# A change to a kernel

A Trainium2 kernel in Tile. Each change is traced through the code before it is run; then its result is given, and at the end why.

## The inputs

From the reference program:

~~~python
D_MODEL = 1024
BATCH = 1
SEQ = 1024
DEPTH = 2
EPS = 1e-6
ROPE_THETA = 10000.0
MASK_VALUE = -1e30
DN_HEADS = 4
DN_DK = 128
DN_DV = 128
DN_CONV = 4
DN_CHUNK = 64
SC_CHANNELS = 512
SC_CONV = 3
HG_HEADS = 4
HG_DK = 128
HG_DV = 128
HG_CHUNK = 64
SWA_PATTERNS = ((128, 1), (512, 4), (2048, 16))
SWA_HEADS = 4
SWA_DH = 128
FFN_HIDDEN = -(-8 * D_MODEL // (3 * 256)) * 256
DN_W = DN_HEADS * DN_DK
DN_VW = DN_HEADS * DN_DV
AB_SPLITS = (2 * DN_W + DN_VW, DN_VW, DN_HEADS, DN_HEADS, SC_CHANNELS, SC_CHANNELS, SC_CHANNELS)
AB_IN = sum(AB_SPLITS)
AB_OUT = DN_VW + SC_CHANNELS
HG_W = HG_HEADS * HG_DK
HG_VW = HG_HEADS * HG_DV
SWA_W = len(SWA_PATTERNS) * SWA_HEADS * SWA_DH
CD_SPLITS = (HG_W, HG_W, HG_VW, HG_VW, SWA_W, SWA_W, SWA_W)
CD_IN = sum(CD_SPLITS)
CD_OUT = HG_VW + SWA_HEADS * SWA_DH
N_EVEN = (DEPTH + 1) // 2
N_ODD = DEPTH // 2
kernel_name = 'hybrid_deltanet_shortconv_hgrn2_dilated_swa'
_drawn_inputs = setup_inputs
def setup_inputs(seed: int = 0) -> dict:
    key = jax.random.key(seed)
    keys = iter(jax.random.split(key, 24))
    f32 = jnp.float32
    def dense(shape, fan_in):
        return jax.random.normal(next(keys), shape, f32) * (fan_in ** -0.5)
    def gain(shape):
        return 1.0 + 0.02 * jax.random.normal(next(keys), shape, f32)
    x = jax.random.normal(next(keys), (BATCH, SEQ, D_MODEL), f32)
    norm_mix_g = gain((DEPTH, D_MODEL))
    norm_ffn_g = gain((DEPTH, D_MODEL))
    norm_final_g = gain((D_MODEL,))
    ab_w_in = dense((N_EVEN, D_MODEL, AB_IN), D_MODEL)
    dn_conv_w = dense((N_EVEN, DN_CONV, 2 * DN_W + DN_VW), DN_CONV)
    dn_a_log = jnp.log(jax.random.uniform(next(keys), (N_EVEN, DN_HEADS), f32, 1.0, 16.0))
    dt = jnp.exp(jax.random.uniform(next(keys), (N_EVEN, DN_HEADS), f32, math.log(1e-3), math.log(1e-1)))
    dn_dt_bias = dt + jnp.log(-jnp.expm1(-dt))
    dn_norm_g = gain((N_EVEN, DN_DV))
    sc_conv_w = dense((N_EVEN, SC_CONV, SC_CHANNELS), SC_CONV)
    ab_w_out = dense((N_EVEN, AB_OUT, D_MODEL), AB_OUT)
    cd_w_in = dense((N_ODD, D_MODEL, CD_IN), D_MODEL)
    hg_lower_bounds = 0.1 * jax.random.normal(next(keys), (N_ODD, HG_W), f32)
    hg_norm_g = gain((N_ODD, HG_DV))
    cd_w_out = dense((N_ODD, CD_OUT, D_MODEL), CD_OUT)
    ffn_w_gate = dense((DEPTH, D_MODEL, FFN_HIDDEN), D_MODEL)
    ffn_w_up = dense((DEPTH, D_MODEL, FFN_HIDDEN), D_MODEL)
    ffn_w_down = dense((DEPTH, FFN_HIDDEN, D_MODEL), FFN_HIDDEN)
    return {'x': x, 'norm_mix_g': norm_mix_g, 'norm_ffn_g': norm_ffn_g, 'norm_final_g': norm_final_g,
            'ab_w_in': ab_w_in, 'dn_conv_w': dn_conv_w, 'dn_a_log': dn_a_log, 'dn_dt_bias': dn_dt_bias,
            'dn_norm_g': dn_norm_g, 'sc_conv_w': sc_conv_w, 'ab_w_out': ab_w_out,
            'cd_w_in': cd_w_in, 'hg_lower_bounds': hg_lower_bounds, 'hg_norm_g': hg_norm_g,
            'cd_w_out': cd_w_out, 'ffn_w_gate': ffn_w_gate, 'ffn_w_up': ffn_w_up, 'ffn_w_down': ffn_w_down}
def setup_inputs(seed=0):
    import zlib
    import numpy as np
    out = dict(_drawn_inputs(seed))
    spreads = {}
    factors = {'norm_ffn_g': 3.262, 'norm_final_g': 2.998, 'dn_norm_g': 7.178, 'hg_norm_g': 8.0}
    for name, (base, spread) in spreads.items():
        noise = np.random.default_rng([zlib.crc32(name.encode()), seed]).standard_normal(out[name].shape)
        drawn = base * np.exp(spread * noise) if base else spread * noise
        out[name] = jnp.asarray(drawn.astype(out[name].dtype))
    for name, factor in factors.items():
        out[name] = (out[name] * factor).astype(out[name].dtype)
    return out
~~~

## The kernel

This version passes the check below. Parts that the changes do not touch are left out, as marked.

~~~python
from contextlib import ExitStack
import numpy as np
import concourse.bass as bass
import concourse.tile as tile
from concourse import mybir
from concourse._compat import with_exitstack
F32 = mybir.dt.float32
F32R = mybir.dt.float32r
I32 = mybir.dt.int32
AF = mybir.ActivationFunctionType
ALU = mybir.AluOpType
PSUM = bass.MemoryType.PSUM
# ... lines 13 to 19 left out
HT = 512
# ... lines 21 to 41 left out
def hybrid_trunk_kernel(ctx: ExitStack, tc: tile.TileContext, x_t, w_all, w_down, w_ba, vecs, c_f, c_i, c_rope, out):
    nc = tc.nc
    V, S, G, T = nc.vector, nc.scalar, nc.gpsimd, nc.tensor
# ... lines 45 to 53 left out
    ring = ctx.enter_context(pool("ring", side="right"))
# ... lines 55 to 80 left out
        return ring.tile([P, 2, DM], F32R, tag="w", name="w", bufs=4)
# ... lines 82 to 85 left out
            raw = ring.tile([P, DM], F32, tag="raw", name="raw", bufs=2)
# ... lines 87 to 108 left out
    def proj(w, hn, order=range(KT), o=None, first=True, last=True, late=False):
# ... lines 110 to 114 left out
        return tuple(p.tile([P, KH, HT], F32R, tag="hn", name=name + "hl"[z], bufs=n) for z in range(2))
# ... lines 116 to 150 left out
        def sums(self, half, cols=ALL, ahead=0):
# ... lines 152 to 217 left out
    class Up:
        def __init__(self, layer, left):
# ... lines 220 to 225 left out
            self.x, self.y, self.z, self.u2, self.g1, self.c22 = {}, {}, {}, {}, {}, {}
# ... lines 227 to 230 left out
        def raw(self, kind, f, spare=False):
            t = self.left.tile([P, DM], F32, tag="spare", name="raw", bufs=1) if spare else \
                ring.tile([P, DM], F32, tag="raw", name="raw", bufs=2)
            dma(t, self.source(kind, f))
            return t
# ... lines 236 to 298 left out
        def p6(self, f, t2):
            self.prod(self.x[f], f, "s2", t2, first=False)
            s = self.u2[f] = self.kept(f < 3, "u2")
# ... lines 302 to 317 left out
        def end12(self, f, b22):
# ... lines 319 to 322 left out
            V.tensor_tensor(h, self.u2.pop(f), z, op=ADD)
# ... lines 324 to 430 left out
                return self.left.tile([P, DM], F32, tag="spare", name="raw", bufs=1)
# ... lines 432 to 434 left out
                return ring.tile([P, DM], F32, tag="raw", name="raw", bufs=2)
# ... lines 436 to 441 left out
                q = (p or hnp).tile([P, KH, HT], F32R, tag="hn", name="hidq", bufs=6 if p else 8)
# ... lines 443 to 478 left out
            weight(0)
            ask_w(spare())
            self.p5(f, t1, psg())
            operand(hx)
            operand(hx)
            self.p7(f, t3)
            self.add22(f)
            weight(1)
            self.combine(f - 1)
            self.ask(f)
            weight(2)
            x = self.bank = psu()
            for k in range(NF // 2):
                w, b = self.lead_w[k // 8], self.lead[k // 2]
                c = slice(k % 8 * P, k % 8 * P + P)
                mm3(x, [(w[:, 0, c], w[:, 1, c], b[:, k % 2, :], b[:, 2 + k % 2, :])], k == 0, k == NF // 2 - 1,
                    skip_group_check=True)
            self.end(f, t4, b22)
        def turn(self, tr, row, b11, b21, hx, close, left, right):
            def sub(eng, dst, x, y):
                eng.tensor_tensor(dst, x, y, op=SUB)
            xa = hx.tile([P, 2, DM], F32, tag="hn", name="xa", bufs=6)
            xu = hx.tile([P, 2, DM], F32R, tag="hn", name="xu", bufs=6)
            for i, kind in enumerate("gu"):
                dma(xa[:, i, :], self.source(kind, 1))
            ga, sa = xa[:, 0, :], xa[:, 1, :]
            w2 = self.raw("g", 2, True)
            u0, g0 = (ring.tile([P, DM], F32, tag="raw", name="raw", bufs=2) for _ in range(2))
            dma(g0, self.source("g", 0))
            dma(u0, self.source("u", 0))
            V.tensor_tensor(sa[:, HT:], sa[:, :HT], sa[:, HT:], op=ADD)
            sub(V, sa[:, :HT], sa[:, HT:], ga[:, :HT])
            split(xu[:, 0, :], xu[:, 1, :], sa)
            self.named(1, xu, "s2", "s1")
            self.part_a(0, g0)
            self.part_a(1, ga)
            self.part_a(2, w2)
            s = self.sums(g0, u0)
            sub(G, u0[:, :HT], g0[:, :HT], u0[:, :HT])
            sub(G, g0[:, HT:], g0[:, HT:], s[:, :HT])
            low = self.prepared(0, s, "s2", "s1")
            self.p1(0, b11)
            low()
            parts = tr.sums(1)
            y = self.y[0] = psg()
            self.prod(y, 0, "a12", b21, last=False, ks=(0,))
            dg = tr.inverse(*parts)
            self.prod(y, 0, "a12", b21, first=False, ks=(1, 2, 3))
            pb = tr.spread(dg)
            self.p1(1, b11)
            self.p2(1, b21, psg())
            self.p1(2, b11)
            self.p2(2, b21, psm())
            tr.short.close()
            self.snaps = left("snaps")
            (a0, b0), (a1, b1) = tr.h[0], tr.h[1]
            lo, hi = slice(0, 2), slice(2, 4)
            t1, b22 = quarter(name="t1"), quarter(name="b22")
            t2, t3, t4 = quarter(hx, "t2"), quarter(hx, "t3"), quarter(hx, "t4")
            self.t12 = t1, t2
            def comb(t, dst, x, y, between=lambda: None):
                for c in (lo, hi):
                    sub(V, dst[:, c, :], x[:, c, :], y[:, c, :])
                    high(t, dst, (c,))
                    if c is lo:
                        between()
            def high(t, src, cs=(lo, hi)):
                for c in cs:
                    S.copy(t[0][:, c, :], src[:, c, :])
            def rest(t, src):
                for c in (lo, hi):
                    sub(V, t[1][:, c, :], src[:, c, :], t[0][:, c, :].bitcast(F32))
            tr.scale(1, row, pb, (0,))
            g = [self.snap(0)]
            low = self.prepared(0, u0, "s3", "a22")
            s = self.left.tile([P, DM], F32, tag="s", name="ws", bufs=1)
            sub(G, s[:, HT:], ga[:, HT:], sa[:, :HT])
            tr.scale(1, row, pb, (1, 2, 3))
            comb(t1, a0, a1, a0)
            low()
# ... lines 559 to 572 stand in the diff
            high(b22, b1)
# ... lines 574 to 584 stand in the diff
            self.p6(2, t2)
            comb(t4, b0, b0, a0, low)
            rest(t4, b0)
            rest(b22, b1)
            close()
            self.right = right("up")
            us = [self.take()]
            self.block_load()
            self.first = [self.hidden()]
            self.p7(0, t3)
            self.add22(0)
            us.append(self.take())
# ... lines 597 to 602 stand in the diff
            low = self.prepared(1, s, None, "s4", us[0])
            low()
            low = self.prepared(2, u2, "s3", "a22", us[1])
            low()
            self.add11(2, g[2])
            self.part(2, w2, None, "s4")
            a, b = self.raw("g", 3), self.raw("u", 3)
            low = self.prepared(3, a, "a11", "a12")
            self.end(0, t4, b22)
            low()
            s = self.sums(a, b)
            self.w3 = a, b, s
            self.gate11(2)
            self.end(1, t4, b22)
            return b22, t3, t4
    class Local(Up):
        def __init__(self, left):
            self.left, self.n = left, 0
            self.qk = {k: dr.tile([2 if k[0] is not None else 4, P, T_LEN], F32, name=f"qk{i}")
                       for i, k in enumerate(PAIRS)}
            self.b12 = dr.tile([P, KH, HT], F32, name="b12")
            self.units = {f: {} for f in range(len(PAIRS) + 1)}
            self.x, self.y, self.z, self.u2, self.g1, self.c22 = {}, {}, {}, {}, {}, {}
            self.snaps = self.right = None
            self.adds, self.stores, self.decays = [], [], {}
        def source(self, kind, f):
            p, h = PAIRS[f]
            base = (4, 0) if p is None else (16 + p * 4, 28 + p * 4)
            return w_all[W_AT["cd", base["gu".index(kind)] + h]]
        def take(self):
            self.n += 1
            if self.n >= 9 and (self.n - 9) % 5 == 0:
                return self.right.tile([P, 2, DM], F32R, tag="w", name="w", bufs=1)
            return unit()
        def kept(self, left, name):
            return self.scratch(name)
        def out(self, f, i, half, tile):
            d = self.qk[PAIRS[f]][i, :, half * HT:(half + 1) * HT]
            self.stores.append(lambda: dma(d, tile))
        def flush(self):
            if self.stores:
                self.stores.pop(0)()
            if self.adds:
                self.adds.pop(0)()
        def turned(self, f):
            return PAIRS[f][0] is not None
        def silu2(self, f, half, d, x):
            th = self.right.tile([P, HT], F32, tag="sw", name="th", bufs=2)
            S.activation(th, x, AF.Tanh, scale=0.5)
            self.flush()
            def add():
                V.scalar_tensor_tensor(d, th, 1.0, x, op0=ADD, op1=MULT)
                self.out(f, 1, half, d)
            self.adds.append(add)
        def bounds(self):
            e, s2 = self.lbe[:, 0:4], self.lbe[:, 4:8]
            raw = vec[:, R_LB:R_LB + 4]
            V.tensor_tensor(e, raw, raw, op=SUB)
            S.activation(e, e, AF.Exp)
            V.reciprocal(s2, e)
            V.tensor_tensor(e, e, s2, op=MULT)
            V.tensor_tensor(self.lb, e, e, op=SUB)
            V.tensor_scalar(self.omlb, self.lb, -1.0, 1.0, op0=MULT, op1=ADD)
        def decay(self, f, step):
            u = f - 4
            if not 0 <= u < 8:
                return
            h, half = divmod(u, 2)
            d = self.qk[None, h][:, :, half * HT:(half + 1) * HT]
            if step == 0:
                x = self.scratch("dx")
                dma(x, d[0])
                self.decays[u] = [x]
                return
            x = self.decays[u][0]
            if step == 1:
                V.tensor_scalar(x, x, -44.0, None, op0=MAX)
            elif step == 2:
                S.activation(x, x, AF.Exp, scale=-1.0)
            elif step == 3:
# ... lines 683 to 759 left out
        def add12(self, f):
            h, z = self.u2.pop(f), self.z[f]
# ... lines 762 to 806 left out
                raws = [self.left.tile([P, DM], F32, tag="spare", name="raw", bufs=1),
                        ring.tile([P, DM], F32, tag="raw", name="raw", bufs=2)]
# ... lines 809 to 846 left out
                self.back = [ring.tile([P, DM], F32, tag="raw", name="raw", bufs=2) for _ in range(2)]
# ... lines 848 to 853 left out
        def early(self, hx):
            def sub(eng, dst, x, y):
                eng.tensor_tensor(dst, x, y, op=SUB)
            xa = hx.tile([P, 2, DM], F32, tag="hn", name="xa", bufs=6)
            xu = hx.tile([P, 2, DM], F32R, tag="hn", name="xu", bufs=6)
            u0, g0 = (ring.tile([P, DM], F32, tag="raw", name="raw", bufs=2) for _ in range(2))
# ... lines 860 to 863 left out
            w2 = self.raw("g", 2, True)
            ga, sa = xa[:, 0, :], xa[:, 1, :]
            self.part_a(0, g0)
            low1 = self.prepared(1, ga, "a11", "a12")
            V.tensor_tensor(sa[:, HT:], sa[:, :HT], sa[:, HT:], op=ADD)
            sub(V, sa[:, :HT], sa[:, HT:], ga[:, :HT])
            split(xu[:, 0, :], xu[:, 1, :], sa)
            self.named(1, xu, "s2", "s1")
            low2 = self.prepared(2, w2, "a11", "a12")
            s = self.sums(g0, u0)
            sub(G, u0[:, :HT], g0[:, :HT], u0[:, :HT])
            sub(G, g0[:, HT:], g0[:, HT:], s[:, :HT])
            low = self.prepared(0, s, "s2", "s1")
            self.begun = ga, sa, w2, u0, g0, (low1, low, low2)
        def turn(self, tr, row, b11, b21, hx, close, left, right):
            def sub(eng, dst, x, y):
                eng.tensor_tensor(dst, x, y, op=SUB)
            ga, sa, w2, u0, g0, lows = self.begun
# ... lines 882 to 902 left out
            def comb(t, dst, x, y, between=lambda: None):
                for c in (lo, hi):
                    sub(V, dst[:, c, :], x[:, c, :], y[:, c, :])
# ... lines 906 to 911 left out
            def rest(t, src):
                for c in (lo, hi):
                    sub(V, t[1][:, c, :], src[:, c, :], t[0][:, c, :].bitcast(F32))
            g = [self.snap(0)]
            low = self.prepared(0, u0, "s3", "a22")
            s = self.left.tile([P, DM], F32, tag="s", name="ws", bufs=1)
            sub(G, s[:, HT:], ga[:, HT:], sa[:, :HT])
# ... lines 919 to 923 left out
            low()
            u1 = self.raw("u", 1)
            tr.scale(1, row, pb, range(KH, KT))
            low = self.prepared(0, g0, None, "s4")
            low()
            u2 = self.raw("u", 2)
            sub(G, u1[:, :HT], ga[:, :HT], u1[:, :HT])
# ... lines 931 to 938 left out
            V.tensor_tensor(sa[:, HT:], u2[:, :HT], u2[:, HT:], op=ADD)
            sub(V, sa[:, :HT], sa[:, HT:], w2[:, :HT])
            low = self.prepared(2, sa, "s2", "s1")
            sub(G, w2[:, HT:], w2[:, HT:], sa[:, :HT])
            sub(G, u2[:, :HT], w2[:, :HT], u2[:, :HT])
            self.p6(0, t2)
            comb(t3, a1, b1, a1, low)
# ... lines 946 to 948 left out
            low = self.prepared(1, u1, "s3", "a22")
            self.p6(2, t2)
            comb(t4, b0, b0, a0, low)
# ... lines 952 to 970 left out
            low = self.prepared(1, s, None, "s4", us)
            low()
# ... lines 973 to 976 left out
            self.part(2, u2, "s3", "a22")
# ... lines 978 to 980 left out
            self.part(2, w2, None, "s4")
# ... lines 982 to 999 left out
            raw = ring.tile([P, DM], F32, tag="raw", name="raw", bufs=2)
# ... lines 1001 to 1006 left out
            q = p.tile([P, KH, HT], F32R, tag="hn", name="hidq", bufs=b)
# ... lines 1008 to 1136 left out
    def mixer_ab(hn, rb, hp, tr, first, later, second, close, wba, steps):
# ... lines 1138 to 1160 left out
        sums = psm()
# ... lines 1162 to 1200 left out
        os3.append(proj(wk(wvz, 0), hn[0], (0, 1), last=False))
        u, raw = later
# ... lines 1203 to 1205 left out
        proj(wk(wvz, 0), hn[0], (2,), os3[2], first=False, last=False)
        r = tr.inverse(*parts)
        proj(wk(wvz, 0), hn[0], (3, 4, 5), os3[2], first=False, last=False)
        pb = tr.spread(r)
        proj(wk(wvz, 0), hn[0], (6, 7), os3[2], first=False)
# ... lines 1211 to 1224 left out
        proj(wk(wqk, 1), hn[1], range(1, KT), early[1, 1], first=False)
# ... lines 1226 to 1228 left out
        with ExitStack() as es:
# ... lines 1230 to 1492 left out
            def delta(yd, xd, load_al, load_cx):
# ... lines 1494 to 1566 left out
                def values(c):
# ... lines 1568 to 1571 left out
                    u2 = None
                    if c < 7:
                        u2 = bt("u2", bufs=1)
                        V.tensor_tensor(u2, v4(pu), hb(sca["cu"][:, c, :]), op=MULT)
                    u = bt("u", bufs=1)
                    S.copy(u, v4(pu))
                    uu[c] = u, u2
                def state(c):
                    cx, sp_, u2 = cxs[c], sts[c], uu[c][1]
                    p2 = psm()
                    for h in range(4):
                        T.matmul(p2[:, h * P:(h + 1) * P], cx[:, h, 0:P], u2[:, h, :], start=True, stop=True)
# ... lines 1584 to 2132 left out
    w0, w1 = ((unit(), ring.tile([P, DM], F32, tag="raw", name="raw", bufs=2)) for _ in range(2))
# ... lines 2134 to 2141 left out
    hn = [[quarter(), quarter()] for _ in range(NH)]
# ... lines 2143 to 2147 left out
        V.scalar_tensor_tensor(lo, x, g, hi.bitcast(F32), op0=MULT, op1=SUB)
# ... lines 2149 to 2161 left out
        u, raw = unit(), ring.tile([P, DM], F32, tag="raw", name="raw", bufs=2)
# ... lines 2163 to 2186 left out
        u, raw = w
# ... lines 2188 to 2197 left out
    ring.tile([P, 24], F32, name="pad")
# ... lines 2199 to 2283 left out
        hn, residual = nxt, hd[1]
# ... lines 2285 to 2347 left out
~~~

## The check

Each version is built for the chip and then run in the instruction-level simulator with its race detector on. The run must end, and the outputs must be finite and agree with the reference within bounds. A version can fail by a data race, a semaphore race, a deadlock, NaN or inf, wrong values, a read of memory that it has not written, or a refusal by the build. The simulator fills memory that was never written with NaN and refuses most reads of bytes that still belong to an earlier tile. Tile gives a tile its slot at its first write; tiles of one tag take their slots in the order in which the code first writes them, while other ready work may be reordered; a deadlock over slots is found when the kernel is built.

## Change 1, to the kernel above

~~~diff
--- before.py
+++ after.py
@@ -559,14 +559,13 @@
             u1 = self.raw("u", 1)
             tr.scale(1, row, pb, range(KH, KT))
             low = self.prepared(0, g0, None, "s4")
-            low()
             u2 = self.raw("u", 2)
-            sub(G, u1[:, :HT], ga[:, :HT], u1[:, :HT])
             rest(t1, a0)
             self.p5(0, t1, psm())
             self.p5(1, t1, psm())
             g.append(self.snap(1))
             comb(t2, a0, b1, a0)
+            low()
             rest(t2, a0)
             self.add11(0, g[0])
             g.append(self.snap(2))
@@ -574,11 +573,10 @@
             V.tensor_tensor(sa[:, HT:], u2[:, :HT], u2[:, HT:], op=ADD)
             sub(V, sa[:, :HT], sa[:, HT:], w2[:, :HT])
             low = self.prepared(2, sa, "s2", "s1")
-            sub(G, w2[:, HT:], w2[:, HT:], sa[:, :HT])
-            sub(G, u2[:, :HT], w2[:, :HT], u2[:, :HT])
             self.p6(0, t2)
             comb(t3, a1, b1, a1, low)
             self.p6(1, t2)
+            sub(V, u1[:, :HT], ga[:, :HT], u1[:, :HT])
             rest(t3, a1)
             self.p5(2, t1, psg())
             low = self.prepared(1, u1, "s3", "a22")
@@ -597,6 +595,8 @@
             self.right.tile([P, 32], F32, name="pad")
             self.p7(1, t3)
             self.add22(1)
+            sub(V, w2[:, HT:], w2[:, HT:], sa[:, :HT])
+            sub(V, u2[:, :HT], w2[:, :HT], u2[:, :HT])
             self.add11(1, g[1])
             self.gate11(0)
             self.gate11(1)
~~~

### Trace

1. The diff, hunk by hunk.
   - Hunk 1, in `Up.turn`: `low()` of `prepared(0, g0, None, "s4")` moves from before `u2 = self.raw("u", 2)` to after `comb(t2, a0, b1, a0)`. The line `sub(G, u1[:, :HT], ga[:, :HT], u1[:, :HT])` leaves. Touched: ring tag "raw" (bufs=2), a weight unit, `ga`.
   - Hunk 2: two `sub(G, ...)` on `w2` and `u2` leave. The `u1` subtraction enters as `sub(V, ...)` after `self.p6(1, t2)`. Touched: "spare" (bufs=1), "raw", and `xa` in `hx` tag "hn".
   - Hunk 3: the `w2` and `u2` subtractions enter as `sub(V, ...)` after `self.add22(1)`.

2. Does each call of `low` run the right closure? After `low = self.prepared(0, g0, None, "s4")` come `u2`, `rest(t1, a0)`, two `p5`, `snap(1)` and `comb(t2, a0, b1, a0)`. That `comb` uses its default `between`, and nothing rebinds `low`. The call therefore runs the g0 closure once. The next binding is `prepared(2, sa, ...)`, run inside `comb(t3, a1, b1, a1, low)`. The one after is `prepared(1, u1, ...)`, run inside `comb(t4, b0, b0, a0, low)`. The bindings close.

3. Can the "raw" slots deadlock? `dma(g0, ...)` is written first and `dma(u0, ...)` second, so both slots are full. `u1` needs one of them. The last printed reader of `u0` is the `low()` of `prepared(0, u0, "s3", "a22")`, placed before `u1`, so `u1` takes that slot. `u2` then needs the slot of `g0`, whose last reader is now traced after the load of `u2`. That load must wait for `low()`. Does `low()` wait for `u2` in any way? Its inputs are `g0` and the unit begun by `prepared(0, g0, ...)`. The lines in between use `t1`, `a0`, `b1`, `t2`, the snaps and PSUM, and none reads `u2`. The first reader of `u2` is `V.tensor_tensor(sa[:, HT:], u2[:, :HT], u2[:, HT:], op=ADD)`, traced after `low()`. The load waits on a DMA-issuing queue, not in front of `low()` on a compute queue, and other ready work may be scheduled first. The wait runs one way, `u2` after `low()`, and costs only load overlap.

4. Is the "s4" low part written before use? Factor 0's s4 is used by `self.end(0, t4, b22)`, traced after `comb(t4, ...)`, far below the moved `low()`. No printed line writes `g0` between the high copy and the low part, and `u2` cannot take its bytes before that read. This closes.

5. Is `u1` transformed in time? Its load precedes, and the new `sub(V, u1[:, :HT], ga[:, :HT], u1[:, :HT])` stands before `low = self.prepared(1, u1, "s3", "a22")`, its first consumer. No line between the old and new places reads `u1`. `ga` is `xa[:, 0, :]`; the writes to `sa` touch `xa[:, 1, :]`. The value is the same.

6. Are `w2` and `u2` transformed in time? The readers after the new place are `prepared(2, u2, "s3", "a22", us[1])` and `part(2, w2, None, "s4")`; both follow hunk 3. Between the old and new places the printed statements name neither tile. `sa[:, :HT]` was set by `sub(V, sa[:, :HT], sa[:, HT:], w2[:, :HT])` and is not written again. The order of the pair is kept: `u2` uses `w2[:, :HT]`, while the first subtraction changes only `w2[:, HT:]`.

7. `sa` now lives past `close()`, `right("up")` and `self.hidden()`. Are its bytes given away? The body of `close` is left out. `xa` comes from `hx`, as do `t3` and `t4`; `self.p7(0, t3)` and `end(0, t4, b22)` follow `close()`, so `hx` is still in use there. `self.hidden()` uses `self.right`, not `hx`. In `hx` the printed tiles `xa`, `xu`, `t2`, `t3`, `t4` make five of six slots, so a longer `xa` blocks none of them. The body of `block_load` is left out; the lives of `u2` and `w2` across it are unchanged, since their last readers did not move.

8. Are the new operands legal? All are F32 SBUF tiles with P partitions starting at the same partition, so the Trainium skill's hang with two SBUF inputs in different quadrants is not met. Output and second input are the same range, read and written element by element, and `tensor_tensor` has no 2-port mode. PSUM is not touched. VectorE and GpSimd both subtract in fp32 here.

9. Ordering across engines: the moved subtractions are ordinary traced instructions, so Tile derives their waits against DMA loads, ScalarE high copies and matmuls. No hand-made semaphore is moved.

10. Weighing: the riskiest new access is the load of `u2` into the slot of `g0` while `low()` is still to come. It closes because `low()` needs nothing from `u2`. The longer life of `sa` closes by `t3` and `t4` in the same pool. No fault was found; the forecast is a pass, with doubt left for the omitted helpers.

Verdict before the run: it passes the check (chance of passing: 88 in 100).

### Result

The version deadlocked.

~~~text
DeadlockException: Deadlock detected!
Tile raw_5082 (needed by I-5083, InstDMACopy from kernel.py::234) is waiting for a slot of tag 'spare' of pool 'sums' (bufs=1); all of that tag's slots are held by raw_4639.
Tile t4l_4778 (needed by I-4920, InstTensorTensor from kernel.py::499) is waiting for a slot of tag 'hn' of pool 'hx' (bufs=6); all of that tag's slots are held by t2h_4773, t2l_4774, t3h_4775, t3l_4776, t4h_4777, xa_4635.
Tile raw_4979 (needed by I-4980, InstDMACopy from kernel.py::234) is waiting for a slot of tag 'raw' (without tag= or offset=, a tile's tag is its name) of pool 'ring' (bufs=2); all of that tag's slots are held by raw_4802, raw_4977.
If the tiles on a line above must be live at the same time, raise bufs= for their tag or give some of them another tag.
  line 2343, in kernel: with _tile.TileContext(nc) as tc:
~~~

## Trying a fix

The second line of the message names the root: `t4l_4778` wants an "hn" slot of `hx` (bufs=6), held by `t2h_4773`, `t2l_4774`, `t3h_4775`, `t3l_4776`, `t4h_4777` and `xa_4635`. `quarter` makes two tiles, so `t2`, `t3` and `t4` need six slots, and `t4l` needs the slot of `xa`. Its first write is in `rest(t4, b0)`. Hunk 3 put `sub(V, w2[:, HT:], w2[:, HT:], sa[:, :HT])`, which reads `xa` through `sa`, behind that write on the same VectorE. The "spare" slot held by `raw_4639` and the "raw" slot held by `raw_4802` are likely `w2` and `u2`, stuck behind it. A repair has to place the last read of `xa` before `rest(t4, b0)`. Beside the `u1` subtraction it stays on VectorE; the `u2` subtraction reads no `xa` and can stay.

~~~diff
--- before.py
+++ after.py
@@ -578,4 +578,5 @@
             self.p6(1, t2)
             sub(V, u1[:, :HT], ga[:, :HT], u1[:, :HT])
+            sub(V, w2[:, HT:], w2[:, HT:], sa[:, :HT])
             rest(t3, a1)
             self.p5(2, t1, psg())
@@ -596,5 +597,4 @@
             self.p7(1, t3)
             self.add22(1)
-            sub(V, w2[:, HT:], w2[:, HT:], sa[:, :HT])
             sub(V, u2[:, :HT], w2[:, :HT], u2[:, :HT])
             self.add11(1, g[1])
~~~

After the patch both late readers of `xa`, through `ga` and `sa`, are traced before `rest(t4, b0)`, so `t4l` can follow in its slot. `w2[:, HT:]` is still written before `part(2, w2, None, "s4")`, and `u2` still reads the unchanged `w2[:, :HT]`. The ends of `w2` and `u2` match the first kernel's. A left-out helper between `close()` and the `u2` subtraction could still hide a second slot cycle, but nothing printed shows one. Chance of passing: 88 in 100.

The patched version passed the check.

The run confirms that placing the `w2` subtraction before `rest(t4, b0)` cures the deadlock, with no order added beyond the reuse of the slot; the patched version was not run on a chip. It gives up the late place of that one subtraction, not its move to VectorE. The try says that a repair has to place that read earlier, which is too strict: the message also offers more `bufs=` for the tag, and that was not tried. That `raw_4639` and `raw_4802` are `w2` and `u2` stays a guess, marked likely. The printed `Local.turn` already has its `w2` subtraction early and needs no mending.

## Why change 1 failed

A tile's slot passes on only after the last use of its old owner, and tiles of one tag are first written in code order. A reader of the old owner that stands behind the new owner's first write, on the same in-order engine, can close a cycle. Before the change, both `w2` and `u1` subtractions stood above `comb(t3, a1, b1, a1, low)`, so `xa` was free well before the last half of `t4` was written.

On a chip. The build stops while the instructions are being ordered, so no program exists and nothing reaches a chip.

The trace in hindsight. Step 7 asked the right question and closed it on a wrong count: "In `hx` the printed tiles `xa`, `xu`, `t2`, `t3`, `t4` make five of six slots, so a longer `xa` blocks none of them." It took each `quarter(hx, ...)` for one tile. The printed helper returns `tuple(p.tile([P, KH, HT], F32R, tag="hn", name=name + "hl"[z], bufs=n) for z in range(2))`, so the sum is 1 + 1 + 6 = 8. Writing the first writes in order would have put `t4l` eighth, ahead of a reader of `sa` now placed below it.

Step 7 also treated the use of `hx` by `t3` and `t4` after `close()` as the thing that keeps `sa` safe, although those tiles draw on the same six slots. Step 10 repeats that as the closing reason. Step 6 is right on the data, but order of values does not settle slot life. Step 3 looked for the deadlock at the load of `u2`; its one-way wait is not what the `hn` line reports, and the patched version passed with that load left where it was. Step 8 says that output and second input are the same range; in the `w2` subtraction it is the first input that equals the output, which changes nothing in its conclusion.

To carry over. When a read of a tile is moved later, expand every helper that allocates from the same tag, list the first writes in code order, and check whether the moved last read still precedes the first write that reuses its slot. Where it does not, look for anything that holds the read behind that write, the order of its engine included; that closes the cycle.
